# A change to a kernel

A Trainium2 kernel in raw Bass. Each change is traced through the code before it is run; then its result is given, and at the end why.

## The inputs

From the reference program:

~~~python
D_MODEL = 1024
BATCH = 1
SEQ = 512
DEPTH = 1
D_MIX = D_MODEL
C_CONV = D_MIX // 2
C_POOL = D_MIX - C_CONV
CONV_HEADS = 8
CONV_WIDTH = 31
POOL_WINDOWS = (2, 4, 8, 16)
N_POOL_GROUPS = len(POOL_WINDOWS)
POOL_GROUP = C_POOL // N_POOL_GROUPS
D_IN = 2 * C_CONV + C_POOL
D_FF = ((8 * D_MODEL // 3 + 255) // 256) * 256
RMS_EPS = 1e-6
LN_EPS = 1e-5
DEPTH_2 = 2
CHUNK = 64
Q_BLOCK = 128
N_A_LAYERS = DEPTH_2 // 2
N_B_LAYERS = DEPTH_2 - N_A_LAYERS
HEAD_DIM = 64
FOX_HEADS = D_MODEL // HEAD_DIM
DIFF_HEADS = D_MODEL // (2 * HEAD_DIM)
DIFF_V_DIM = 2 * HEAD_DIM
D_FF_2 = 2816
CONV_WIDTH_2 = 3
ROPE_THETA = 10000.0
RMS_EPS_2 = 1e-5
DN_ALPHA = (2 * DEPTH_2) ** 0.25
DN_BETA = (8 * DEPTH_2) ** -0.25
_drawn_inputs = setup_inputs
def setup_inputs(seed=0):
    out = dict(first_inputs(seed))
    for name, value in second_inputs(seed + 1).items():
        if name != "x":
            out[name + "_2"] = value
    return out
def setup_inputs(seed=0):
    import zlib
    import numpy as np
    out = dict(_drawn_inputs(seed))
    spreads = {}
    factors = {'b_in': 5.846, 'ln_b': 5.491, 'b_subln_g_2': 8.0, 'ffn_conv_b_2': 6.331}
    for name, (base, spread) in spreads.items():
        noise = np.random.default_rng([zlib.crc32(name.encode()), seed]).standard_normal(out[name].shape)
        drawn = base * np.exp(spread * noise) if base else spread * noise
        out[name] = __import__('jax').numpy.asarray(drawn.astype(out[name].dtype))
    for name, factor in factors.items():
        out[name] = (out[name] * factor).astype(out[name].dtype)
    return out
~~~

## The kernel

This version passes the check below. Parts that the changes do not touch are left out, as marked.

~~~python
from contextlib import ExitStack, contextmanager
import numpy as np
import concourse.bass as bass
from concourse import mybir
P = 128
S = 512
D = 1024
DT = D // P
QT = S // P
C_CONV = 512
CT = C_CONV // P
TAPS = 31
WINDOWS = (2, 4, 8, 16)
PAD = 16
# ... lines 15 to 17 left out
HEAD = 64
FOX_HEADS = D // HEAD
DIFF_HEADS = D // (2 * HEAD)
CHUNK = 64
RMS_EPS, LN_EPS, SUB_EPS = 1e-6, 1e-5, 1e-5
ALPHA = 4.0 ** 0.25
LAMBDA_INIT = 0.8 - 0.6 * float(np.exp(-0.3))
MASKED = -1.0e30
UNITS = DT
# ... lines 27 to 38 left out
SPLIT = 2
STAGES = {}
_item, _turn = 0, DT
for _name, _n, _t in (("in", 12, 12), ("out", 8, 8), ("gu0", 2 * FT, 2 * FT), ("down0", 8 * len(DOWN), 8),
                      ("qkv1", 4 * UNITS, 4 * UNITS), ("out1", 8, 8), ("gu1", 2 * FT, 2 * FT),
                      ("down1", 8 * len(DOWN), 8), ("qkv2", 4 * UNITS, 4 * UNITS), ("out2", 8, 8),
                      ("gu2", 2 * FT, 2 * FT), ("down2", 8 * len(DOWN), 8), ("back", 0, 8)):
# ... lines 46 to 51 stand in the diff
for _name, _n in (("g_mix", 8), ("b_in", 12), ("b_dw", 4), ("ln_g", 4), ("ln_b", 4), ("s_pool", 4),
                  ("g_ffn", 8), ("g_final", 8), ("ln_attn_g_2", 16), ("ln_attn_b_2", 16),
                  ("ln_ffn_g_2", 16), ("ln_ffn_b_2", 16), ("b_subln_g_2", 1)):
    ROWS0[_name] = (_row, _n)
    _row += _n
ROWS_OF = [_row, TAPS * CT, 2 * 44, 2 * 44, 2 * 44, 2 * 44]
class Nth:
    def __init__(self, base, it=0, per=0):
        if isinstance(it, int):
            base, it, per = base + it * per, 0, 0
        self.base, self.it, self.per = base, it, per
    def __add__(self, k):
        return Nth(self.base + k, self.it, self.per)
    def times(self, m, k=0):
        return Nth(self.base * m + k, self.it, self.per * m)
    def n(self, k=0):
        return self.base + k if isinstance(self.it, int) else self.it * self.per + (self.base + k)
    def slot(self, size):
        assert self.per % size == 0
        return self.base % size
    def round(self, size, k=0):
        if isinstance(self.it, int):
            return self.base // size + k
        assert self.per % size == 0
        return self.it * (self.per // size) + (self.base // size + k)
class Chain:
    def __init__(self, eng, sem):
        self.eng, self.sem, self.count, self.it, self.per = eng, sem, 0, None, 0
    def did(self, ins):
        ins.then_inc(self.sem, 1)
        self.count += 1
    def sync(self):
        if self.it is None:
            self.eng.wait_ge(self.sem, self.count)
        else:
            self.eng.wait_ge(self.sem, self.it * self.per + self.count)
    def link(self, ins):
        self.did(ins)
        self.sync()
# ... lines 91 to 98 left out
def two_blocks(nc, A, out):
    ctx = ExitStack()
    with ctx:
        def sb(name, shape, dt=F32, stack=None):
            return (stack or ctx).enter_context(nc.sbuf_tensor(name, shape, dt))
        def pb(name, dt=F32):
            return ctx.enter_context(nc.psum_tensor(name, [P, 512], dt))
        def sem(name):
            return ctx.enter_context(nc.semaphore(name))
        def sems(name, n):
            return [sem(f"{name}{i}") for i in range(n)]
        xres = sb("xres", [P, DT, S])
        XH = sb("XH", [P, DT, S], F32R)
        XL = sb("XL", [P, DT, S], F32R)
        raw = sb("raw", [P, RAW, DT, P])
        WH = sb("WH", [P, SPLIT, DT, P], F32R)
        WL = sb("WL", [P, SPLIT, DT, P], F32R)
        par = sb("par", [P, 6 * P])
        ident = sb("ident", [P, P])
# ... lines 118 to 121 left out
        small = sb("small", [P, 96])
        tmp = [work[:, 0, :], work[:, 1, :]]
        ssum, ssq, rstd, mean = (work[:, i, :] for i in (2, 3, 4, 5))
        first = ExitStack()
        xin = sb("xin", [P, QT, D], stack=first)
        prow = sb("prow", [P, 6, P], stack=first)
        upad = sb("upad", [P, CT, TAPS - 1 + S], stack=first)
        sig = sb("sig", [P, 2, S], stack=first)
        vconv = sb("vconv", [P, CT, S], stack=first)
        ppad = sb("ppad", [P, CT, PAD + S], stack=first)
        psums = sb("psums", [P, 2, PAD + S], stack=first)
# ... lines 133 to 138 stand in the diff
        ffn = ExitStack()
        HH = sb("HH", [P, FT, S], F32R, stack=ffn)
        HL = sb("HL", [P, FT, S], F32R, stack=ffn)
        act_g = sb("act_g", [P, 2, S], stack=ffn)
        hid = sb("hid", [P, 2, S], stack=ffn)
        ffn.close()
        att = ExitStack()
        QKH = sb("QKH", [P, 2, 2, S], F32R, stack=att)
        QKL = sb("QKL", [P, 2, 2, S], F32R, stack=att)
        VH = sb("VH", [P, 2, S], F32R, stack=att)
        VL = sb("VL", [P, 2, S], F32R, stack=att)
# ... lines 150 to 168 left out
        yout = sb("yout", [P, 2 * QT, S], stack=back)
        back.close()
        lam_row = [small[0:1, 40:42], small[0:1, 42:44], small[0:1, 44:45]]
        bank = [pb("bank0"), pb("bank1")]
        sc = [pb("score0"), pb("score1")]
# ... lines 174 to 179 stand in the diff
        rope_in = sem("rope_in")
        w_landed = sems("w_landed", RAW)
        first_map = sem("first_map")
        w_hi = sem("w_hi")
        w_lo = sem("w_lo")
        item_done = sem("item_done")
        bank_read = sems("bank_read", 2)
        consts = sem("consts")
        turned_x = sem("turned_x")
        turned_par = sem("turned_par")
        par_ok = sem("par_ok")
# ... lines 191 to 193 left out
        sum_tiles = sem("sum_tiles")
        stats_done = sem("stats_done")
        var_ready = sem("var_ready")
        rstd_ready = sem("rstd_ready")
        xn_ready = sem("xn_ready")
        x_hi = sem("x_hi")
        x_lo = sem("x_lo")
# ... lines 201 to 206 stand in the diff
        h_lo = sems("h_lo", 2)
        g_act = sem("g_act")
        ff_lin = sems("ff_lin", 2)
        gate_done = sem("gate_done")
# ... lines 211 to 233 left out
        y_turned = sem("y_turned")
        y_out = sem("y_out")
        slots = [*h_lo, *hid_ready, *ex, *pt_l, *o_read, qk_lo, sub_lo]
        def pcol(name, t):
# ... lines 238 to 243 stand in the diff
            return w.rearrange("(k p) n -> p k n", p=P)
        w_in, w_out0 = cols(A["w_in"][0]), cols(A["w_out"][0])
        w_gate, w_up = cols(A["w_gate"][0]), cols(A["w_up"][0])
        a_in, a_out = cols(A["a_w_in_2"][0]), cols(A["a_w_out_2"][0])
        kv_w, b_q, b_out = cols(A["kv_w_2"]), cols(A["b_w_q_2"][0]), cols(A["b_w_out_2"][0])
        ff_in = [cols(A["ffn_w_in_2"][i]) for i in range(2)]
        downs = [cols(A["w_down"][0])] + [cols(A["ffn_w_out_2"][i]) for i in range(2)]
# ... lines 251 to 264 left out
        def _(sp):
            def load(g, src, kt=DT):
                if not (isinstance(g.it, int) and g.base < RAW):
                    sp.wait_ge(w_lo, g.n(1 - RAW))
                sp.dma_start(raw[:, g.slot(RAW), 0:kt, 0:src.shape[2]], src).then_inc(w_landed[g.slot(RAW)], 16)
            def stage(name, times, per, source):
                with sp.Fori(0, times) as it:
                    for j in range(per):
                        load(Nth(STAGES[name][0] + j, it, per), *source(it, j))
# ... lines 274 to 284 stand in the diff
                return source
            def pairs(wa, wb, first_b=0):
                def source(it, j):
                    return ((wa, wb)[j % 2][:, :, bass.ds(it * 2 * P + (j // 2 + (first_b if j % 2 else 0)) * P, P)],)
# ... lines 289 to 297 left out
            sp.wait_ge(item_done, STAGES["qkv1"][0])
            sp.dma_start(wf[:, :, :], a_in[:, :, 3 * D:3 * D + FOX_HEADS]).then_inc(wf_in, 16)
            sp.dma_start(small[0:FOX_HEADS, 48:49], A["a_b_f_2"].rearrange("o h -> h o")).then_inc(wf_in, 16)
            def units(name, wq, wk, wv):
                with sp.Fori(0, UNITS) as it:
                    for j in range(4):
                        g = Nth(STAGES[name][0] + j, it, 4)
                        if j < 2 and name == "qkv2":
                            src = (wq, wk)[j]
                            sp.wait_ge(w_lo, g.n(1 - RAW))
                            sp.dma_start(raw[:, g.slot(RAW), :, 0:HEAD],
                                         src[:, :, bass.ds(it * HEAD, HEAD)]).then_inc(first_map, 16)
                            sp.wait_ge(first_map, it * 32 + 16 * (j + 1))
                            sp.dma_start(raw[:, g.slot(RAW), :, HEAD:P],
                                         src[:, :, bass.ds(it * HEAD + D // 2, HEAD)]).then_inc(w_landed[g.slot(RAW)], 16)
# ... lines 313 to 334 left out
        def _(pool):
            own = Chain(pool, gv)
            def low(g, kt=DT):
                pool.wait_ge(w_hi, g.n(1))
                s = g.slot(SPLIT)
                pool.tensor_tensor(WL[:, s, 0:kt, :], raw[:, g.slot(RAW), 0:kt, :], WH[:, s, 0:kt, :].bitcast(F32),
                                   ALU.subtract).then_inc(w_lo, 1)
            pool.memset(ident[:, :], 0.0).then_inc(consts, 1)
# ... lines 343 to 346 left out
            for c in range(CT):
                pool.memset(ppad[:, c, 0:PAD], 0.0).then_inc(consts, 1)
                pool.memset(upad[:, c, 0:TAPS - 1], 0.0).then_inc(consts, 1)
            for c in range(2):
                pool.memset(psums[:, c, 0:PAD], 0.0).then_inc(consts, 1)
# ... lines 352 to 359 left out
            pool.tensor_copy(identb[:, :], ident[:, :]).then_inc(consts, 1)
            for n, q in enumerate(slots):
                pool.memset(small[:, 64 + n:65 + n], 0.0).then_inc(q, OPEN)
            def lows_of_x(m, src):
                for t in range(DT):
                    pool.wait_ge(x_hi, DT * m + t + 1)
                    pool.tensor_tensor(XL[:, t, :], src(t), XH[:, t, :].bitcast(F32),
                                       ALU.subtract).then_inc(x_lo, 1)
# ... lines 368 to 378 stand in the diff
                    own.link(pool.tensor_tensor(dst[:, PAD:], src[:, PAD:], src[:, PAD - d:PAD + S - d], ALU.add))
                    src, d, side = dst, 2 * d, 1 - side
# ... lines 381 to 386 stand in the diff
                                   ALU.subtract).then_inc(pool_lo, 1)
            for c in range(CT):
                pool.wait_ge(cv_hi, c + 1)
                pool.tensor_tensor(XL[:, c, :], vconv[:, c, :], XH[:, c, :].bitcast(F32),
                                   ALU.subtract).then_inc(cv_lo, 1)
            def lows(name, times, per):
                with pool.Fori(0, times) as it:
                    for j, kt in enumerate(loop_with_sizes(name, per)):
                        low(Nth(STAGES[name][0] + j + 2, it, per), kt)
            def lows_of_hidden(name, layer):
                with pool.Fori(0, FT // 2) as it:
                    for j in range(2):
# ... lines 399 to 402 left out
                        pool.tensor_tensor(HL[:, bass.ds(it * 2 + j, 1), :], hid[:, j:j + 1, :],
                                           HH[:, bass.ds(it * 2 + j, 1), :].bitcast(F32), ALU.subtract).then_inc(h_lo[j], 1)
# ... lines 405 to 422 left out
            def unit_lows(iu, au):
                for j in range(4):
# ... lines 425 to 428 left out
                    if j < 2 and iu is not None:
                        pool.wait_ge(qk_hi, iu.times(2, 2 * UNITS + j).n(1))
                        pool.tensor_tensor(QKL[:, iu.slot(2), j, :], qk[:, :], QKH[:, iu.slot(2), j, :].bitcast(F32),
                                           ALU.subtract).then_inc(qk_lo, 1)
# ... lines 433 to 441 left out
        def _(pe):
            def product(out_, wh, wl, xh, xl, start, stop):
                pe.matmul(out_, wh, xl, start=start, stop=False)
                pe.matmul(out_, wh, xh, start=False, stop=False)
                return pe.matmul(out_, wl, xh, start=False, stop=stop)
            def step(g, b, hi, lo, k0, k, kt, start, stop):
                if k == 0:
                    pe.wait_ge(w_lo, g.n(1))
                s = g.slot(SPLIT)
                mm = product(bank[b][:, :], WH[:, s, k, :], WL[:, s, k, :], hi[:, k0 + k, :], lo[:, k0 + k, :],
                             start and k == 0, stop and k == kt - 1)
                if k == kt - 1:
                    mm.then_inc(item_done, 1)
            def item(g, b, hi, lo, k0, kt, start, stop):
                for k in range(kt):
# ... lines 457 to 477 stand in the diff
                    for j in range(4):
                        whole(name, j, it, x=x)
            def normed(m):
                return lambda k: pe.wait_ge(x_lo, DT * m + k + 1)
            def down(name, layer):
                for q in h_lo:
                    pe.wait_ge(q, (layer + 1) * FT // 2 + OPEN)
# ... lines 485 to 491 left out
            def stats(m, centred):
                pe.wait_ge(sum_tiles, DT * (m + 1))
                mm = pe.matmul(sc[0][:, :], ones[:, :], ssq, start=True, stop=True)
                if centred:
                    mm = pe.matmul(sc[1][:, :], ones[:, :], ssum, start=True, stop=True)
                mm.then_inc(stats_done, 1)
            pe.wait_ge(consts, 3)
            pe.wait_ge(x_in, 16 * QT)
# ... lines 500 to 516 stand in the diff
                pe.wait_ge(ypool_ready, i + 1)
                if i >= 2:
                    pe.wait_ge(pool_out, i - 1)
                pe.matmul(tb[i % 2][:, :], wpool[:, i, :], ypool[:, i, :], start=True, stop=True).then_inc(pool_mm, 1)
            pe.wait_ge(cv_sum, CT)
# ... lines 522 to 528 stand in the diff
            stats(2, False)
            pe.wait_ge(wf_in, 32)
            for k in range(DT):
                pe.wait_ge(xn_ready, 2 * DT + k + 1)
                mm = pe.matmul(sc[0][0:FOX_HEADS, :], wf[:, k, :], xres[:, k, :], start=(k == 0), stop=(k == DT - 1))
            mm.then_inc(gate_done, 1)
            def unit_steps(name, u, ready=None):
# ... lines 536 to 551 left out
            def turn_v(name, layer, u):
                pe.wait_ge(bank_read[0], u.times(4, STAGES[name][1] + 2).round(2, 1))
                bank_free(u.times(4, STAGES[name][1] + 3))
                for q in range(QT):
                    mm = pe.transpose(bank[1][:, q * P:(q + 1) * P], vt[:, q * P:(q + 1) * P], ident[:, :])
                mm.then_inc(v_turned, 1)
# ... lines 558 to 567 left out
            def turn_map(b, used, src, i):
                pe.wait_ge(pn[b], used.n(1))
                pe.wait_ge(pt_l[b], used.n() + OPEN)
                for j in range(i + 1):
                    mm = pe.transpose(tb[b][:, j * P:(j + 1) * P], src[:, j * P:(j + 1) * P], ident[:, :])
                mm.then_inc(t_done[b], 1)
            def attend(e, slot, turn):
                pe.wait_ge(o_read[e], turn.n() + OPEN)
                for j in range(QT):
                    mm = product(ob[e][:, j * P:], VH[:, slot, j * P:(j + 1) * P], VL[:, slot, j * P:(j + 1) * P],
# ... lines 578 to 596 left out
            def fox_slot(u):
                slot = u.slot(2)
                def work_of(sl):
                    if sl == 1:
                        turn_v("qkv1", 0, u)
                    if sl < 8:
# ... lines 603 to 606 left out
                        rows = slice(HEAD * (sl % 2), HEAD * (sl % 2) + HEAD)
# ... lines 608 to 617 left out
            def fox_part(iu, au):
                if au is None:
                    unit_steps_fed("qkv1", 2)
                elif iu is None:
                    def ready(k):
# ... lines 623 to 636 left out
            def diff_slot(u):
                slot = u.slot(2)
                first = 4 * UNITS
                def work_of(sl):
# ... lines 641 to 644 left out
                    if sl < 8:
                        if sl == 0:
                            pe.wait_ge(qk_lo, u.times(2, 2).n() + OPEN)
                        rows = slice(HEAD * (sl % 2), HEAD * (sl % 2) + HEAD)
# ... lines 649 to 661 left out
            def diff_part(iu, au):
                if au is None:
                    unit_steps_fed("qkv2", 4)
                    pe.wait_ge(lam_a, 1)
                    pe.matmul(tb[0][:, 0:1], ones[0:1, :], lam_row[2], start=True, stop=True).then_inc(lam_b, 1)
                    pe.wait_ge(lam_d, 1)
                elif iu is None:
                    def ready(k):
# ... lines 670 to 681 left out
            stats(6, True)
            pe.wait_ge(x_hi, 7 * DT)
            for n in range(2 * QT):
                u = Nth(STAGES["back"][1] + n)
                bank_free(u)
                for k in range(4):
                    mm = pe.transpose(bank[u.slot(2)][:, k * P:(k + 1) * P],
                                      xres[:, n % 2 * 4 + k, n // 2 * P:(n // 2 + 1) * P], ident[:, :])
                mm.then_inc(y_turned, 1)
# ... lines 691 to 713 stand in the diff
                    act.wait_ge(item_done, g.n(1 - SPLIT))
                act.activation(WH[:, g.slot(SPLIT), 0:kt, :], raw[:, g.slot(RAW), 0:kt, :], ACT.Copy).then_inc(w_hi, 1)
            def warm(func):
                act.activation(small[:, 90:91], small[:, 46:47], func)
            def root(m):
                act.wait_ge(var_ready, m + 1)
                act.activation(rstd, work[:, 1, :], ACT.Sqrt).then_inc(rstd_ready, 1)
            def norm_rms(m, src):
                root(m)
                for t in range(DT):
                    act.wait_ge(xn_ready, DT * m + t + 1)
                    act.activation(XH[:, t, :], src(t), ACT.Copy).then_inc(x_hi, 1)
            def norm_ln(m, g, b, split=True):
                root(m)
                for t in range(DT):
                    act.wait_ge(xn_ready, DT * m + t + 1)
                    y = act.activation(xres[:, t, :], tmp[t % 2], ACT.Identity, bias=b(t), scale=g(t))
                    if split:
                        own.link(y)
                        act.activation(XH[:, t, :], xres[:, t, :], ACT.Copy).then_inc(x_hi, 1)
                    else:
                        y.then_inc(x_hi, 1)
            def highs(name, times, per):
# ... lines 737 to 760 stand in the diff
                    act.wait_ge(pool_lo, i - 1)
                act.activation(mixp[:, i % 2, :], tb[i % 2][:, :], ACT.Copy, scale=pcol("s_pool", i)).then_inc(pool_out, 1)
                act.wait_ge(pool_out, i + 1)
                act.activation(XH[:, CT + i, :], mixp[:, i % 2, :], ACT.Copy).then_inc(pool_hi, 1)
            act.wait_ge(cv_var, 1)
            act.activation(rstd, work[:, 1, :], ACT.Sqrt).then_inc(cv_rstd, 1)
            for c in range(CT):
                act.wait_ge(cv_n, 2 + c)
                own.link(act.activation(vconv[:, c, :], vconv[:, c, :], ACT.Silu, bias=pcol("ln_b", c), scale=pcol("ln_g", c)))
                act.activation(XH[:, c, :], vconv[:, c, :], ACT.Copy).then_inc(cv_hi, 1)
            highs("out", 2, 4)
            norm_rms(1, lambda t: tmp[t % 2])
            def hidden_hi(it, j, layer, name):
                act.wait_ge(bank_read[1], Nth(STAGES[name][1] + 2 * j + 1, it, 4).round(2, 1))
                act.activation(HH[:, bass.ds(it * 2 + j, 1), :], hid[:, j:j + 1, :], ACT.Copy).then_inc(h_hi, 1)
            warm(ACT.Silu)
            with act.Fori(0, FT // 2) as it:
                for j in range(2):
                    g = Nth(STAGES["gu0"][0] + 2 * j, it, 4)
                    high(g + 2)
                    act.wait_ge(item_done, g.n(1))
                    act.wait_ge(bank_read[1], Nth(STAGES["gu0"][1] + 2 * j + 1, it, 4).round(2, -1))
                    act.activation(act_g[:, j, :], bank[0][:, :], ACT.Silu).then_inc(bank_read[0], 1)
# ... lines 784 to 788 left out
            act.activation(tmp[1][0:FOX_HEADS, :], tmp[1][0:FOX_HEADS, :], ACT.Exp).then_inc(gate_b, 1)
# ... lines 790 to 809 left out
            def fox_part(iu, au):
                for sl in range(13):
# ... lines 812 to 824 left out
                    if iu is not None and sl in SLOT_OF_ITEM:
                        j = SLOT_OF_ITEM.index(sl)
                        if j < 2:
                            act.wait_ge(item_done, iu.times(4, STAGES["qkv1"][0] + j + 1).n())
                            act.activation(QKH[:, iu.slot(2), j, :], bank[j][:, :], ACT.Copy,
                                           scale=1.0 if j else HEAD ** -0.5).then_inc(qk_hi, 1)
# ... lines 831 to 837 left out
            def conv_hidden(name, layer):
                warm(ACT.Silu)
                with act.Fori(0, FT // 2) as it:
                    for j in range(2):
                        g = Nth(STAGES[name][0] + 2 * j, it, 4)
                        for side, dst in ((0, act_g), (1, hid)):
# ... lines 844 to 850 left out
                            act.activation(dst[:, j, :], bank[side][:, :], ACT.Identity, bias=ff_par(layer - 1, 3, n),
                                           scale=ff_par(layer - 1, 2, n)).then_inc(ff_lin[side], 1)
# ... lines 853 to 868 left out
            def diff_part(iu, au):
                first = 4 * UNITS
                before = None if au is None or (isinstance(au.it, int) and au.base == 0) else au + -1
                for sl in range(13):
# ... lines 873 to 890 left out
                    if iu is not None:
# ... lines 892 to 897 left out
                        if sl in (4, 8):
                            j = sl // 4 - 1
                            act.wait_ge(item_done, iu.times(4, STAGES["qkv2"][0] + j + 1).n())
                            for r in range(4):
                                o = r + 1 - 2 * (r % 2)
                                act.activation(rot[32 * r:32 * r + 32, :], bank[j][32 * o:32 * o + 32, :], ACT.Copy).then_inc(rot_ready, 1)
# ... lines 904 to 920 left out
            warm(ACT.Sqrt)
            norm_ln(6, lambda t: pcol("ln_ffn_g_2", DT + t), lambda t: pcol("ln_ffn_b_2", DT + t), split=False)
        @block.vector
        def _(dve):
            own = Chain(dve, dv)
            def add_squares(x, count):
                own.link(dve.tensor_tensor(tmp[0], x, x, ALU.mult))
                dve.tensor_tensor(ssq, ssq, tmp[0], ALU.add).then_inc(*count)
            def clear_sums():
                own.did(dve.memset(ssum, 0.0))
                own.link(dve.memset(ssq, 0.0))
            clear_sums()
# ... lines 933 to 948 stand in the diff
                    own.link(dve.tensor_tensor(tmp[0], mean, mean, ALU.mult))
                    own.link(dve.scalar_tensor_tensor(out=tmp[1], in0=sc[0][:, :], scalar=1.0 / width, in1=tmp[0],
                                                      op0=ALU.mult, op1=ALU.subtract))
                    own.link(dve.tensor_scalar(tmp[1], tmp[1], 0.0, eps, ALU.max, ALU.add))
                else:
                    own.link(dve.tensor_scalar(tmp[1], sc[0][:, :], 1.0 / width, eps, ALU.mult, ALU.add))
                dve.reciprocal(tmp[1], tmp[1]).then_inc(var, 1)
                clear_sums()
            def norm(m, scale, centred, in_place):
# ... lines 958 to 962 left out
                for t in range(DT):
# ... lines 964 to 968 left out
                    if centred:
                        own.link(dve.tensor_tensor(tmp[t % 2], xres[:, t, :], rstd, ALU.mult))
                        dve.tensor_tensor(tmp[t % 2], tmp[t % 2], mean, ALU.subtract).then_inc(xn_ready, 1)
                    else:
                        dst = xres[:, t, :] if in_place else tmp[t % 2]
                        dve.scalar_tensor_tensor(out=dst, in0=xres[:, t, :], scalar=pcol(scale, t), in1=rstd,
                                                 op0=ALU.mult, op1=ALU.mult).then_inc(xn_ready, 1)
# ... lines 976 to 998 stand in the diff
            own.link(dve.tensor_tensor(mean, mean, rstd, ALU.mult))
            for c in range(CT):
                own.link(dve.tensor_tensor(vconv[:, c, :], vconv[:, c, :], rstd, ALU.mult))
                dve.tensor_tensor(vconv[:, c, :], vconv[:, c, :], mean, ALU.subtract).then_inc(cv_n, 1)
            def residual(name, m, items_of_tile, factor, centred):
                per = (2 if centred else 1) * 2
                with own.loop(DT // 2, per) as it:
                    for j in range(2):
# ... lines 1007 to 1009 left out
                        dve.wait_ge(item_done, last.n(1))
                        dve.scalar_tensor_tensor(out=r, in0=r, scalar=factor, in1=bank[j][:, :].rearrange("p (a s) -> p a s", a=1),
                                                 op0=ALU.mult, op1=ALU.add).then_inc(bank_read[j], 1)
                        dve.wait_ge(bank_read[j], u.round(2, 1))
                        dve.wait_ge(sum_tiles, Nth(DT * m + j, it, 2).n())
# ... lines 1015 to 1017 left out
                        dve.tensor_tensor(ssq, ssq, tmp[0], ALU.add).then_inc(sum_tiles, 1)
            residual("out", 1, 1, 1.0, False)
            norm(1, "g_ffn", False, False)
            with dve.Fori(0, FT // 2) as it:
                for j in range(2):
                    g, u = Nth(STAGES["gu0"][0] + 2 * j + 1, it, 4), Nth(STAGES["gu0"][1] + 2 * j, it, 4)
                    dve.wait_ge(item_done, g.n(1))
                    dve.wait_ge(bank_read[0], u.round(2, 1))
# ... lines 1026 to 1141 left out
            def diff_part(iu, au):
                first = 4 * UNITS
                for sl in range(13):
                    if au is not None:
# ... lines 1146 to 1151 left out
                        if sl in (2, 4, 6, 8):
# ... lines 1153 to 1160 left out
                            dve.scalar_tensor_tensor(out=pmap[:, m, 0:k], in0=pmap[:, m, 0:k], scalar=small[:, 8 + m:9 + m],
                                                     in1=pmap[:, m + 1, 0:k], op0=ALU.mult, op1=ALU.subtract).then_inc(pn[i % 2], 1)
# ... lines 1163 to 1165 left out
                    if iu is not None and sl in (5, 9):
                        j = (sl - 5) // 4
                        scale = 1.0 if j else HEAD ** -0.5
                        dve.wait_ge(rot_ready, iu.times(8, 4 * j).n(4))
                        dve.wait_ge(qk_lo, iu.times(2, j).n() + OPEN)
                        dve.scalar_tensor_tensor(out=qk[:, :], in0=bank[j][:, :], scalar=scale, in1=rope[:, 0, :],
                                                 op0=ALU.mult, op1=ALU.mult).then_inc(bank_read[j], 1)
                        own.link(dve.scalar_tensor_tensor(out=rot[:, :], in0=rot[:, :], scalar=scale, in1=rope[:, 1, :],
                                                          op0=ALU.mult, op1=ALU.mult))
                        dve.wait_ge(bank_read[j], iu.times(4, STAGES["qkv2"][1] + j).round(2, 1))
                        dve.tensor_tensor(qk[:, :], qk[:, :], rot[:, :], ALU.add).then_inc(roped, 1)
# ... lines 1177 to 1185 left out
            conv_hidden("gu2", 2)
            residual("down2", 6, len(DOWN), ALPHA, True)
            norm(6, None, True, False)
            for n in range(2 * QT):
# ... lines 1190 to 1196 stand in the diff
    ang = (np.arange(S, dtype=np.float32)[None, :] * inv[:, None]).astype(np.float32)
    cos, sin = np.cos(ang).astype(np.float32), np.sin(ang).astype(np.float32)
    return np.stack([np.concatenate([cos, cos, cos, cos]), np.concatenate([-sin, sin, -sin, sin])])
NAMES = ["x", "g_mix", "w_in", "b_in", "w_dw", "b_dw", "ln_g", "ln_b", "w_pool", "s_pool", "w_out", "g_ffn",
         "w_gate", "w_up", "w_down", "g_final", "a_w_in_2", "a_b_f_2", "a_w_out_2", "kv_w_2", "b_w_q_2",
         "b_lambda_2", "b_subln_g_2", "b_w_out_2", "ffn_w_in_2", "ffn_conv_w_2", "ffn_conv_b_2",
# ... lines 1203 to 1215 left out
~~~

## The check

Each version is built for the chip and then run in the instruction-level simulator with its race detector on. The run must end, and the outputs must be finite and agree with the reference within bounds. A version can fail by a data race, a semaphore race, a deadlock, NaN or inf, wrong values, a read of memory that it has not written, or a refusal by the build. The simulator fills memory that was never written with NaN and refuses most reads of bytes that still belong to an earlier tile.

## Change 1, to the kernel above

~~~diff
--- before.py
+++ after.py
@@ -46,6 +46,10 @@
     STAGES[_name] = (_item, _turn)
     _item, _turn = _item + _n, _turn + _t
 ITEMS = _item
+IN_ORDER = [("gate", 0), ("value", 0), ("pool", 0), ("pool", 1), ("gate", 1), ("value", 1),
+            ("gate", 3), ("value", 3), ("gate", 2), ("value", 2), ("pool", 2), ("pool", 3)]
+PE_TILE = 3
+DIAG_CHUNK = 8
 SIZES = {"down0": 2 * DOWN, "down1": 2 * DOWN, "down2": 2 * DOWN}
 ROWS0 = {}
 _row = 0
@@ -133,6 +137,12 @@
         ypool = sb("ypool", [P, CT, S], stack=first)
         wpool = sb("wpool", [P, CT, P], stack=first)
         mixp = sb("mixp", [P, 2, S], stack=first)
+        tap_h = sb("tap_h", [P, TAPS], F32R, stack=first)
+        tap_l = sb("tap_l", [P, TAPS], stack=first)
+        dg_h = sb("dg_h", [P, TAPS, P], F32R, stack=first)
+        dg_l = sb("dg_l", [P, TAPS, P], F32R, stack=first)
+        u_h = sb("u_h", [P, TAPS - 1 + S], F32R, stack=first)
+        u_l = sb("u_l", [P, TAPS - 1 + S], F32R, stack=first)
         cnts = sb("cnts", [P, PAD], stack=first)
         icnt = sb("icnt", [P, PAD], stack=first)
         first.close()
@@ -174,6 +184,7 @@
         tb = [pb("turned0"), pb("turned1")]
         ob = [pb("attended0"), pb("attended1")]
         x_in = sem("x_in")
+        rows0_in = sem("rows0_in")
         par_in = sem("par_in")
         small_in = sem("small_in")
         wf_in = sem("wf_in")
@@ -201,6 +212,12 @@
         cv_sum = sem("cv_sum")
         cv_stats, cv_var, cv_rstd = sem("cv_stats"), sem("cv_var"), sem("cv_rstd")
         cv_n, cv_hi, cv_lo = sem("cv_n"), sem("cv_hi"), sem("cv_lo")
+        squared = sem("squared")
+        taps_split = sem("taps_split")
+        diag_h, diag_l = sem("diag_h"), sem("diag_l")
+        u_hi, u_lo = sem("u_hi"), sem("u_lo")
+        pe_conv = sem("pe_conv")
+        pe_conv_out = sem("pe_conv_out")
         ypool_ready, pool_mm = sem("ypool_ready"), sem("pool_mm")
         pool_out, pool_hi, pool_lo = sem("pool_out"), sem("pool_hi"), sem("pool_lo")
         h_hi = sem("h_hi")
@@ -238,6 +255,8 @@
             return par[:, ROWS0[name][0] + t:ROWS0[name][0] + t + 1]
         def tap(j, c):
             return par[:, P + j * CT + c:P + j * CT + c + 1]
+        def in_item(kind, c):
+            return IN_ORDER.index((kind, c))
         def ff_par(layer, what, n):
             return par[:, bass.ds(n + ((2 + 2 * layer + what // 2) * P + (what % 2) * 44), 1)]
         def cols(w):
@@ -274,11 +293,34 @@
             xv = A["x"][0].rearrange("(q p) d -> p q d", p=P)
             for q in range(QT):
                 sp.dma_start(xin[:, q, :], xv[:, q, :]).then_inc(x_in, 16)
-            for n in range(12):
-                c = CT + n // 2 if n < 8 and n % 2 == 0 else n // 2 if n < 8 else n
+            def load_in(n):
+                kind, c = IN_ORDER[n]
+                c += {"gate": CT, "value": 0, "pool": 2 * CT}[kind]
                 load(Nth(n), w_in[:, :, c * P:(c + 1) * P])
-                if n == 3:
-                    sp.dma_start(wpool[:, :, :], A["w_pool"][0].rearrange("i g h -> g i h")).then_inc(small_in, 16)
+            def rows(i, r, src, signal):
+                n = src.shape[0]
+                sp.dma_start(prow[r:r + n, i, :], src).then_inc(signal, 16)
+            load_in(0)
+            load_in(1)
+            for name, (r, n) in ROWS0.items():
+                src = A[name]
+                if len(src.shape) == 1:
+                    src = src.rearrange("(t p) -> t p", p=P)
+                else:
+                    src = src.rearrange("l (t p) -> (l t) p", p=P)
+                rows(0, r, src, rows0_in)
+            load_in(2)
+            load_in(3)
+            rows(1, 0, A["w_dw"][0].rearrange("j (c p) -> (j c) p", p=P), par_in)
+            for layer in range(2):
+                taps = A["ffn_conv_w_2"][layer].rearrange("j (c p) -> j c p", p=P)
+                rows(2 + 2 * layer, 0, taps[0], par_in)
+                rows(2 + 2 * layer, 44, taps[1], par_in)
+                rows(3 + 2 * layer, 0, taps[2], par_in)
+                rows(3 + 2 * layer, 44, A["ffn_conv_b_2"][layer].rearrange("(c p) -> c p", p=P), par_in)
+            sp.dma_start(wpool[:, :, :], A["w_pool"][0].rearrange("i g h -> g i h")).then_inc(small_in, 16)
+            for n in range(4, 12):
+                load_in(n)
             def tiles(w, first=0):
                 def source(it, j):
                     return (w[:, :, bass.ds(it * 4 * P + (first + j) * P, P)],)
@@ -368,11 +410,10 @@
             low(Nth(0))
             low(Nth(1))
             lows_of_x(0, lambda t: tmp[t % 2])
-            for n in range(12):
-                low(Nth(n + 2))
-            pool.wait_ge(cv_n, 1)
-            for i, w in enumerate(WINDOWS):
-                pool.wait_ge(bank_read[i % 2], (DT + 8 + i) // 2 + 1)
+            def pooled(i):
+                w = WINDOWS[i]
+                n = in_item("pool", i)
+                pool.wait_ge(bank_read[n % 2], (DT + n) // 2 + 1)
                 src, d, side = ppad[:, i, :], 1, 0
                 while d < w:
                     dst = psums[:, side, :]
@@ -381,6 +422,24 @@
                 own.did(pool.tensor_tensor(ypool[:, i, 0:w], src[:, PAD:PAD + w], icnt[:, 0:w], ALU.mult))
                 own.link(pool.tensor_scalar(ypool[:, i, w:], src[:, PAD + w:], 1.0 / w, None, ALU.mult))
                 pool.tensor_tensor(ypool[:, i, :], ypool[:, i, :], ppad[:, i, PAD:], ALU.subtract).then_inc(ypool_ready, 1)
+            for n in range(12):
+                low(Nth(n + 2))
+                if n == 2:
+                    pool.wait_ge(taps_split, 2)
+                    for a in range(0, TAPS, DIAG_CHUNK):
+                        k = min(DIAG_CHUNK, TAPS - a)
+                        pool.tensor_tensor(dg_l[:, a:a + k, :], ident[:, :].unsqueeze(1).broadcast_to([P, k, P]),
+                                           tap_l[:, a:a + k].unsqueeze(2).broadcast_to([P, k, P]), ALU.mult).then_inc(diag_l, 1)
+                    pool.wait_ge(cv_n, 1)
+                if n == 5:
+                    pooled(0)
+                if n == 7:
+                    pooled(1)
+                if n == 10:
+                    pool.wait_ge(u_hi, 1)
+                    pool.tensor_tensor(u_l[:, :], upad[:, PE_TILE, :], u_h[:, :].bitcast(F32), ALU.subtract).then_inc(u_lo, 1)
+            pooled(2)
+            pooled(3)
             for i in range(CT):
                 pool.wait_ge(pool_hi, i + 1)
                 pool.tensor_tensor(XL[:, CT + i, :], mixp[:, i % 2, :], XH[:, CT + i, :].bitcast(F32),
@@ -457,21 +516,26 @@
                     step(g, b, hi, lo, k0, k, kt, start, stop)
             def bank_free(u):
                 pe.wait_ge(bank_read[u.slot(2)], u.round(2))
-            def two_items(name, ready):
+            def two_items(name, ready, order=tuple(range(DT))):
                 g, u = STAGES[name]
-                for k in range(DT):
+                for k in order:
                     ready(k)
                     for j in range(2):
-                        if k == 0:
+                        if k == order[0]:
                             bank_free(Nth(u + j))
-                        step(Nth(g + j), (u + j) % 2, XH, XL, 0, k, DT, True, True)
+                            pe.wait_ge(w_lo, g + j + 1)
+                        s = (g + j) % SPLIT
+                        mm = product(bank[(u + j) % 2][:, :], WH[:, s, k, :], WL[:, s, k, :], XH[:, k, :], XL[:, k, :],
+                                     k == order[0], k == order[-1])
+                        if k == order[-1]:
+                            mm.then_inc(item_done, 1)
             def whole(name, j, it=0, per=4, x=(XH, XL)):
                 u = Nth(STAGES[name][1] + j, it, per)
                 bank_free(u)
                 item(Nth(STAGES[name][0] + j, it, per), u.slot(2), *x, 0, DT, True, True)
-            def stage(name, times, ready=None, x=(XH, XL)):
+            def stage(name, times, ready=None, x=(XH, XL), order=tuple(range(DT))):
                 if ready:
-                    two_items(name, ready)
+                    two_items(name, ready, order)
                 for j in range(2, 4):
                     whole(name, j, x=x)
                 with pe.Fori(1, times) as it:
@@ -500,17 +564,29 @@
             for t in range(DT):
                 if t >= 2:
                     pe.wait_ge(bank_read[t % 2], t // 2)
+                    pe.wait_ge(squared, t - 1)
                 for q in range(QT):
                     mm = pe.transpose(bank[t % 2][:, q * P:(q + 1) * P], xin[:, q, t * P:(t + 1) * P], ident[:, :])
                 mm.then_inc(turned_x, 1)
-            pe.wait_ge(par_in, 16 * PAR_LOADS)
-            for i, n in enumerate(ROWS_OF):
-                mm = pe.transpose(tb[i // 4][:, i % 4 * P:i % 4 * P + n], prow[0:n, i, :], ident[0:n, 0:n])
+            def turn_rows(i):
+                n = ROWS_OF[i]
+                return pe.transpose(tb[i // 4][:, i % 4 * P:i % 4 * P + n], prow[0:n, i, :], ident[0:n, 0:n])
+            pe.wait_ge(rows0_in, 16 * len(ROWS0))
+            turn_rows(0).then_inc(turned_par, 1)
+            stats(0, False)
+            pe.wait_ge(par_in, 16 * TAP_LOADS)
+            for i in range(1, len(ROWS_OF)):
+                mm = turn_rows(i)
             mm.then_inc(turned_par, 1)
-            stats(0, False)
             two_items("in", normed(0))
             for n in range(2, 12):
                 whole("in", n)
+            pe.wait_ge(u_lo, 1)
+            pe.wait_ge(diag_h, TAPS)
+            pe.wait_ge(diag_l, -(-TAPS // DIAG_CHUNK))
+            for j in range(TAPS):
+                mm = product(ob[0][:, :], dg_h[:, j, :], dg_l[:, j, :], u_h[:, j:j + S], u_l[:, j:j + S], j == 0, j == TAPS - 1)
+            mm.then_inc(pe_conv, 1)
             pe.wait_ge(small_in, 16)
             pe.wait_ge(par_ok, 2)
             for i in range(CT):
@@ -522,7 +598,8 @@
             pe.matmul(sc[0][:, :], ones[:, :], ssq, start=True, stop=True)
             pe.matmul(sc[1][:, :], ones[:, :], ssum, start=True, stop=True).then_inc(cv_stats, 1)
             pe.wait_ge(pool_lo, CT)
-            stage("out", 2, lambda k: pe.wait_ge(cv_lo, min(k + 1, CT)))
+            stage("out", 2, lambda k: pe.wait_ge(cv_lo, k + 1) if k < CT else None,
+                  order=(*range(CT, DT), *range(CT)))
             stats(1, False)
             stage("gu0", FT // 2, normed(1))
             down("down0", 0)
@@ -691,23 +768,6 @@
         @block.scalar
         def _(act):
             own = Chain(act, av)
-            def rows(i, r, src):
-                n = src.shape[0]
-                act.dma_start(prow[r:r + n, i, :], src).then_inc(par_in, 16)
-            for name, (r, n) in ROWS0.items():
-                src = A[name]
-                if len(src.shape) == 1:
-                    src = src.rearrange("(t p) -> t p", p=P)
-                else:
-                    src = src.rearrange("l (t p) -> (l t) p", p=P)
-                rows(0, r, src)
-            rows(1, 0, A["w_dw"][0].rearrange("j (c p) -> (j c) p", p=P))
-            for layer in range(2):
-                taps = A["ffn_conv_w_2"][layer].rearrange("j (c p) -> j c p", p=P)
-                rows(2 + 2 * layer, 0, taps[0])
-                rows(2 + 2 * layer, 44, taps[1])
-                rows(3 + 2 * layer, 0, taps[2])
-                rows(3 + 2 * layer, 44, A["ffn_conv_b_2"][layer].rearrange("(c p) -> c p", p=P))
             def high(g, kt=DT):
                 act.wait_ge(w_landed[g.slot(RAW)], g.round(RAW, 1) * 16)
                 if not (isinstance(g.it, int) and g.base < SPLIT):
@@ -737,24 +797,42 @@
                 with act.Fori(0, times) as it:
                     for j, kt in enumerate(loop_with_sizes(name, per)):
                         high(Nth(STAGES[name][0] + j + 2, it, per), kt)
-            high(Nth(0))
-            high(Nth(1))
+            for t in range(DT):
+                act.wait_ge(turned_x, t + 1)
+                if t >= 2:
+                    act.wait_ge(sum_tiles, t - 1)
+                act.activation(tmp[t % 2], bank[t % 2][:, :], ACT.Square).then_inc(squared, 1)
+                if t in (2, 5):
+                    high(Nth(t // 4))
+            warm(ACT.Sqrt)
             norm_rms(0, lambda t: tmp[t % 2])
             act.wait_ge(par_ok, 2)
-            for n in range(12):
+            gates = 0
+            for n, (kind, c) in enumerate(IN_ORDER):
                 high(Nth(n + 2))
                 u = Nth(STAGES["in"][1] + n)
-                if n < 8 and n % 2 == 0:
-                    c = n // 2
+                if kind == "gate":
                     act.wait_ge(item_done, n + 1)
-                    if c >= 2:
-                        act.wait_ge(bank_read[1], (DT + 2 * (c - 2) + 1) // 2 + 1)
-                    act.activation(sig[:, c % 2, :], bank[0][:, :], ACT.Sigmoid, bias=pcol("b_in", CT + c)).then_inc(bank_read[0], 1)
-                elif n >= 8:
+                    if gates >= 2:
+                        used = [i for i, x in enumerate(IN_ORDER) if x[0] == "value"][gates - 2]
+                        act.wait_ge(bank_read[1], (DT + used) // 2 + 1)
+                    act.activation(sig[:, gates % 2, :], bank[0][:, :], ACT.Sigmoid, bias=pcol("b_in", CT + c)).then_inc(bank_read[0], 1)
+                    gates += 1
+                elif kind == "pool":
                     act.wait_ge(item_done, n + 1)
                     act.wait_ge(consts, CONSTS)
-                    act.activation(ppad[:, n - 8, PAD:], bank[u.slot(2)][:, :], ACT.Identity,
-                                   bias=pcol("b_in", n)).then_inc(bank_read[u.slot(2)], 1)
+                    act.activation(ppad[:, c, PAD:], bank[u.slot(2)][:, :], ACT.Identity,
+                                   bias=pcol("b_in", 2 * CT + c)).then_inc(bank_read[u.slot(2)], 1)
+                if n == 4:
+                    act.wait_ge(taps_split, 2)
+                    for j in range(TAPS):
+                        act.activation(dg_h[:, j, :], ident[:, :], ACT.Copy,
+                                       scale=tap_h[:, j:j + 1].bitcast(F32)).then_inc(diag_h, 1)
+                if n == 10:
+                    act.wait_ge(bank_read[1], (DT + in_item("value", PE_TILE)) // 2 + 1)
+                    act.activation(u_h[:, :], upad[:, PE_TILE, :], ACT.Copy).then_inc(u_hi, 1)
+            act.wait_ge(pe_conv, 1)
+            act.activation(vconv[:, PE_TILE, :], ob[0][:, :], ACT.Identity, bias=pcol("b_dw", PE_TILE)).then_inc(pe_conv_out, 1)
             for i in range(CT):
                 act.wait_ge(pool_mm, i + 1)
                 if i >= 2:
@@ -933,16 +1011,18 @@
             for t in range(DT):
                 dve.wait_ge(turned_x, t + 1)
                 dve.tensor_copy(xres[:, t, :], bank[t % 2][:, :]).then_inc(bank_read[t % 2], 1)
-                dve.wait_ge(bank_read[t % 2], t // 2 + 1)
+                dve.wait_ge(squared, t + 1)
                 if t:
                     dve.wait_ge(sum_tiles, t)
-                add_squares(xres[:, t, :], (sum_tiles, 1))
+                dve.tensor_tensor(ssq, ssq, tmp[t % 2], ALU.add).then_inc(sum_tiles, 1)
+            def rows_out(i):
+                n = ROWS_OF[i]
+                own.did(dve.tensor_copy(par[:, i * P:i * P + n], tb[i // 4][:, i % 4 * P:i % 4 * P + n]))
+            dve.wait_ge(bank_read[0], DT // 2)
+            dve.wait_ge(bank_read[1], DT // 2)
             dve.wait_ge(turned_par, 1)
-            for i, n in enumerate(ROWS_OF):
-                own.did(dve.tensor_copy(par[:, i * P:i * P + n], tb[i // 4][:, i % 4 * P:i % 4 * P + n]))
+            rows_out(0)
             own.sync()
-            dve.memset(small[:, 46:47], SUB_EPS).then_inc(par_ok, 1)
-            dve.tensor_scalar(small[:, 47:48], pcol("b_subln_g_2", 0), 1.0 - LAMBDA_INIT, None, ALU.mult).then_inc(par_ok, 1)
             def moments(centred, var, width, eps):
                 if centred:
                     own.link(dve.tensor_scalar(mean, sc[1][:, :], 1.0 / width, None, ALU.mult))
@@ -976,23 +1056,49 @@
             def counted(per):
                 return lambda first, times: own.loop(times, per)
             norm(0, "g_mix", False, False)
+            dve.wait_ge(turned_par, 2)
+            for i in range(1, len(ROWS_OF)):
+                rows_out(i)
+            own.sync()
+            dve.memset(small[:, 46:47], SUB_EPS).then_inc(par_ok, 1)
+            dve.tensor_scalar(small[:, 47:48], pcol("b_subln_g_2", 0), 1.0 - LAMBDA_INIT, None, ALU.mult).then_inc(par_ok, 1)
+            own.link(dve.tensor_copy(tap_h[:, :], par[:, P + PE_TILE:P + PE_TILE + TAPS * CT:CT]))
+            dve.tensor_tensor(tap_l[:, :], par[:, P + PE_TILE:P + PE_TILE + TAPS * CT:CT], tap_h[:, :].bitcast(F32),
+                              ALU.subtract).then_inc(taps_split, 2)
             dve.wait_ge(consts, CONSTS)
             dve.reciprocal(icnt[:, :], cnts[:, :]).then_inc(cv_n, 1)
-            for c in range(CT):
-                n = 2 * c + 1
+            def gated(c):
+                n = in_item("value", c)
+                k = [x[1] for x in IN_ORDER if x[0] == "gate"].index(c)
                 dve.wait_ge(item_done, n + 1)
-                dve.wait_ge(bank_read[0], (DT + 2 * c) // 2 + 1)
+                dve.wait_ge(bank_read[0], (DT + n - 1) // 2 + 1)
                 dve.scalar_tensor_tensor(out=upad[:, c, TAPS - 1:], in0=bank[1][:, :], scalar=pcol("b_in", c),
-                                         in1=sig[:, c % 2, :], op0=ALU.add, op1=ALU.mult).then_inc(bank_read[1], 1)
-                dve.wait_ge(bank_read[1], (DT + 2 * c + 1) // 2 + 1)
-                own.link(dve.tensor_scalar(vconv[:, c, :], upad[:, c, 0:S], tap(0, c), pcol("b_dw", c), ALU.mult, ALU.add))
-                for j in range(1, TAPS):
+                                         in1=sig[:, k % 2, :], op0=ALU.add, op1=ALU.mult).then_inc(bank_read[1], 1)
+                dve.wait_ge(bank_read[1], (DT + n) // 2 + 1)
+            def taps(c, a, b):
+                if a == 0:
+                    own.link(dve.tensor_scalar(vconv[:, c, :], upad[:, c, 0:S], tap(0, c), pcol("b_dw", c), ALU.mult, ALU.add))
+                for j in range(max(a, 1), b):
                     own.link(dve.scalar_tensor_tensor(out=vconv[:, c, :], in0=upad[:, c, j:j + S], scalar=tap(j, c),
                                                       in1=vconv[:, c, :], op0=ALU.mult, op1=ALU.add))
-                if c:
-                    dve.wait_ge(cv_sum, c)
+            def add_conv(c, k):
+                if k:
+                    dve.wait_ge(cv_sum, k)
                 own.did(dve.tensor_tensor(ssum, ssum, vconv[:, c, :], ALU.add))
                 add_squares(vconv[:, c, :], (cv_sum, 1))
+            gated(0)
+            taps(0, 0, TAPS)
+            add_conv(0, 0)
+            gated(1)
+            taps(1, 0, TAPS // 2)
+            gated(PE_TILE)
+            taps(1, TAPS // 2, TAPS)
+            add_conv(1, 1)
+            gated(2)
+            taps(2, 0, TAPS)
+            add_conv(2, 2)
+            dve.wait_ge(pe_conv_out, 1)
+            add_conv(PE_TILE, 3)
             dve.wait_ge(cv_stats, 1)
             moments(True, cv_var, C_CONV, LN_EPS)
             dve.wait_ge(cv_rstd, 1)
@@ -1190,7 +1296,7 @@
                 u = Nth(STAGES["back"][1] + n)
                 dve.wait_ge(y_turned, n + 1)
                 dve.tensor_copy(yout[:, n, :], bank[u.slot(2)][:, :]).then_inc(bank_read[u.slot(2)], 1)
-PAR_LOADS = len(ROWS0) + 1 + 8
+TAP_LOADS = 1 + 8
 CONSTS = 3 + 2 * CT + 2 + PAD + 1 + 3
 def rope_tables():
     inv = (1.0 / (np.float32(10000.0) ** (np.arange(0, HEAD, 2, dtype=np.float32) / np.float32(HEAD)))).astype(np.float32)
~~~

### Trace

1. Hunks in diff order.
   - `IN_ORDER`, `PE_TILE = 3` and `DIAG_CHUNK = 8` are added.
   - SBUF gains `tap_h`, `tap_l`, `dg_h`, `dg_l`, `u_h`, `u_l`.
   - Semaphores gain `rows0_in`, `squared`, `taps_split`, `diag_h`, `diag_l`, `u_hi`, `u_lo`, `pe_conv`, `pe_conv_out`.
   - SP takes over the `prow` loads, split between `rows0_in` and `par_in`.
   - Pool interleaves `pooled(i)`, `dg_l` and `u_l` with the weight lows.
   - PE gets an order for `two_items`, a wait on `squared`, a split of the row transposes, and 31 diagonal products into `ob[0]`.
   - ACT squares the turned tiles from `bank[t % 2]`, adds `warm(ACT.Sqrt)`, and writes `dg_h`, `u_h` and `vconv[:, 3]`.
   - DVE drops its own squares, delays rows 1 to 5 and the `small[:, 46:47]` memset until after `norm(0)`, and reorders the convolution.

2. Space. New bytes per partition: 124 + 124 + 15872 + 15872 + 2168 + 2168 = 36328. They lie in the `first` overlay, which previously held about 67 KiB, next to an `ffn` overlay of about 96 KiB. The peak therefore grows by at most a few KiB. The total needs `RAW` and omitted allocations, so it cannot be formed.

3. Loads. `load_in(0)` has kind gate, column tile 4; n=1 is value 0; n=2 is pool 0 at tile 8. `rows0_in` gets one 16 per `ROWS0` name, and PE waits for `16 * len(ROWS0)`. `par_in` gets 1 + 2*4 = 9 loads, which matches `TAP_LOADS`. Could SP block before the rows are issued? Any `w_lo` wait up to load 3 needs only early items, whose highs are issued inside the square loop at t=2 and t=5. These need `x_in`, issued first. No cycle appears.

4. Square loop. At t=0 ACT waits `turned_x` 1 and reads `bank[0]`; DVE waits the same value and reads `bank[0]` in `tensor_copy`. Nothing orders the two reads. The data do not conflict, but the Trainium skill's PSUM page counts simultaneous reads by two engines of one bank and quadrant as a collision. Whether the check models read against read is not shown. For reuse, at t=2 PE waits `bank_read[0]` 1 and `squared` 1, and ACT waits `sum_tiles` 1 before overwriting `tmp[0]`. At t=7 PE waits `bank_read[1]` 3 and `squared` 6. DVE waits `squared` t+1 before its add. The data order is sound.

5. Row transposes. `turn_rows(0)` writes `tb[0]` columns 0 to 116 and raises `turned_par` to 1. DVE then reads those columns. PE passes `stats(0, False)`, which waits only for `sum_tiles` 8, then `par_in`, and writes `tb[0]` from column 128 for i=1. Does PE wait for the DVE read? Neither wait covers `rows_out(0)`, since DVE raised `sum_tiles` to 8 before it. The bytes are disjoint but the bank is the same. This is a possible bank conflict, dependent on how finely the check looks.

6. Scratch before the first norm. ACT runs `warm(ACT.Sqrt)` straight after the eight squares. Its body is `act.activation(small[:, 90:91], small[:, 46:47], func)`. The printed writer of column 46 is `dve.memset(small[:, 46:47], SUB_EPS).then_inc(par_ok, 1)`. That memset now stands after `norm(0, "g_mix", False, False)`. ACT's `act.wait_ge(par_ok, 2)` stands after `norm_rms(0, ...)`, also behind the warm.

7. Can the memset nevertheless come first? DVE's `norm(0)` uses `rstd`, produced by `root(0)` on ACT, which is queued behind the warm. Even the last `xn_ready` of the norm depends on it. So on every schedule the warm reads column 46 before DVE writes it. Other printed writes to `small` are columns 48 and 64 upwards; the lambda row uses 40 to 44. None touches 46. Omitted Pool lines could in principle write it, but no printed line does. In the old ACT text no printed warm preceded the `par_ok` wait. The read therefore meets the NaN fill.

8. Taps. `par[:, 131:255:4]` gives 31 columns, the last at 251 = 128 + 30*4 + 3, matching `tap(30, 3)`. `own.sync()` covers the `par` writes, and the link covers `tap_h`. `taps_split` rises by 2 after `tap_l`. ACT issues 31 `diag_h` increments; Pool issues chunks 8, 8, 8, 7, so `diag_l` is 4, equal to `-(-31 // 8)`. ACT passed `consts, CONSTS` at n=2, before reading `ident` at n=4.

9. Item order. Value positions are 1, 5, 7, 9, all odd, so `bank[1]`; gate positions are 0, 4, 6, 8, all `bank[0]`. Pool positions 2, 3, 10, 11 alternate. For the third gate, `used` is 1 and the wait is (8+1)//2 + 1 = 5, covering value 0's read of `sig` slot 0. For the fourth, `used` is 5, wait 7. `gated(3)` takes k=2 and `gated(2)` takes k=3, agreeing with the ACT slots. Pool tile 0 waits `bank_read[0]` 6; tile 3 waits `bank_read[1]` 10. These counts match.

10. Tile 3 convolution. `u_h` waits `bank_read[1]` (8+7)//2 + 1 = 8, so `upad[:, 3]` is complete, its left pad covered by `consts`. `u_l` follows `u_hi`. Slices run to 30+512 = 542, the buffer's width. The product starts at j=0 and ends at j=30 on `ob[0]`, whose ACT reader waits `pe_conv`; `add_conv(3, 3)` waits `pe_conv_out`. Item 11 does not depend on `u_lo` in a way that closes a cycle.

11. Output order. Tiles 4 to 7 run first after `pool_lo` 4, then 0 to 3 with `cv_lo` k+1. `start` holds for k=4 and `stop` for k=3, one clear per bank, so accumulation is preserved.

12. Weighing. The arithmetic, tap indices and counts hold. Two PSUM overlaps are possible failures, depending on bank-level checking. The early read of `small[:, 46:47]` is fixed by program order and the norm dependency, so it is certain on the printed lines. The forecast is a refusal at that unwritten read, with a bank conflict as the main alternative.

Verdict before the run: it reads memory that it has not written, or goes out of bounds (chance of passing: 20 in 100).

### Result

The version failed with a data race.

~~~text
PsumBankConflict: PSUM bank conflict (core 0): Activation READ(bank0) and the earlier DVE READ(bank0) both use PSUM bank 0, partitions 0-31, and nothing orders them: the earlier instruction is DVE instruction #3 and engine Activation is only synchronized with DVE instructions through #0.
Prior Instruction I-7184 : DVE TensorCopy wait:S[turned_x]>=1 out=[dt.float32@xres_set:[[4096, 128], [1, 512]]] in=[dt.float32@bank0_set:[[512, 128], [1, 512]]]  update:S[bank_read0]++1
Current Instruction I-5516 : ACT Activation wait:S[turned_x]>=1 out=[dt.float32@work_set:[[3072, 128], [1, 512]]] in=[dt.float32@bank0_set:[[512, 128], [1, 512]], 0, 1, 0] func=ActivationFunctionType.Square  update:S[squared]++1
~~~

## Trying a fix

Step 4 found this: ACT's Square and DVE TensorCopy #3 both wait only for turned_x 1 and read bank0; ACT knows DVE through #0. ACT must wait for bank_read. Step 5's tb[0] overlap is the same slip; step 6's unwritten column 46 is mended too.

~~~diff
--- before.py
+++ after.py
@@ -576,4 +576,5 @@
             stats(0, False)
             pe.wait_ge(par_in, 16 * TAP_LOADS)
+            pe.wait_ge(var_ready, 1)
             for i in range(1, len(ROWS_OF)):
                 mm = turn_rows(i)
@@ -802,7 +803,9 @@
                 if t >= 2:
                     act.wait_ge(sum_tiles, t - 1)
+                act.wait_ge(bank_read[t % 2], t // 2 + 1)
                 act.activation(tmp[t % 2], bank[t % 2][:, :], ACT.Square).then_inc(squared, 1)
                 if t in (2, 5):
                     high(Nth(t // 4))
+            act.wait_ge(par_ok, 1)
             warm(ACT.Sqrt)
             norm_rms(0, lambda t: tmp[t % 2])
@@ -1009,4 +1012,5 @@
                 own.link(dve.memset(ssq, 0.0))
             clear_sums()
+            dve.memset(small[:, 46:47], SUB_EPS).then_inc(par_ok, 1)
             for t in range(DT):
                 dve.wait_ge(turned_x, t + 1)
@@ -1061,5 +1065,4 @@
                 rows_out(i)
             own.sync()
-            dve.memset(small[:, 46:47], SUB_EPS).then_inc(par_ok, 1)
             dve.tensor_scalar(small[:, 47:48], pcol("b_subln_g_2", 0), 1.0 - LAMBDA_INIT, None, ALU.mult).then_inc(par_ok, 1)
             own.link(dve.tensor_copy(tap_h[:, :], par[:, P + PE_TILE:P + PE_TILE + TAPS * CT:CT]))
~~~

Each Square now follows the DVE copy of its bank, and `squared` already holds PE back from reuse. `var_ready` 1 comes after the `own.sync()` that covers `rows_out(0)`, and its producers need no later PE work, so no cycle closes. `par_ok` still totals 2, with its first increment before the warm. The remaining risk is a conflict in left-out lines; a pass is more likely than not. Chance of passing: 77 in 100.

The patched version passed the check.

The run confirms that the patched version passes; it was not run on a chip. The wait on `bank_read` cures the reported fault and gives up the overlap of copy and Square; with that wait kept, ACT could instead read `xres`, which leaves DVE the only reader of the bank. The `var_ready` wait holds PE past `rows_out(0)` until the reciprocal, and that `norm(0)` raises it rests on left-out lines. Neither it nor the moved memset was tested alone.

## Why change 1 failed

The rule comes from the message, and the Trainium skill's PSUM page agrees: two engines on one bank and quadrant at once collide, "reads against reads included". Before the change DVE alone read the turned bank: it copied, waited for `bank_read`, then squared `xres[:, t, :]` in SBUF.

A chip could be harmed too. The PSUM page reports error 1004 and mostly wrong data for colliding readers, and here one semaphore value releases both engines. The chip behaviour of this kernel is not run.

The trace in hindsight. Step 4 found the exact pair, then set it aside with "Whether the check models read against read is not shown" and called the data order sound. The PSUM page it cites includes reads, and the check reports the conflict as a data race. Step 12 then ranked it as merely possible. Nothing orders the two reads at t = 0 on any schedule, and they stand in the first trip, before the `warm`.

Steps 6 and 7 hold on the printed lines as a later fault, which no run showed by itself. Step 7's list of the other printed writes to `small` leaves out column 47, which DVE's `tensor_scalar` writes; its conclusion about column 46 is not changed by that. In the patched version the memset of column 46 precedes the copies, and ACT waits for `par_ok` 1 before the `warm`.

Step 5's `tb[0]` overlap, PE writing row 1 beside DVE reading row 0, is also unordered on the printed lines, and no run showed it by itself. The patched version makes PE wait for `var_ready` 1 first.

To carry over. When work on a PSUM tile moves to a second engine, check that every pair of accesses by the two engines to one bank and quadrant is ordered, two reads included. A shared wait on the producer's semaphore orders each reader after the producer, but not the two readers against each other.
